# A change to a kernel

A Trainium2 kernel in Tile. Each change is traced through the code before it is run; then its result is given, and at the end why.

## The inputs

From the reference program:

~~~python
D_MODEL = 1024
BATCH = 1
SEQ = 1024
DEPTH = 2
CONV_WIDTH_MIX = D_MODEL // 2
CONV_GROUPS = 8
CONV_K = 3
DIFF_HEADS = 4
DIFF_HEAD_DIM = 64
DIFF_WIDTH = DIFF_HEADS * 2 * DIFF_HEAD_DIM
IN_WIDTH = 3 * CONV_WIDTH_MIX + 3 * DIFF_WIDTH
SPLITS = [CONV_WIDTH_MIX, 2 * CONV_WIDTH_MIX, 3 * CONV_WIDTH_MIX,
          3 * CONV_WIDTH_MIX + DIFF_WIDTH, 3 * CONV_WIDTH_MIX + 2 * DIFF_WIDTH]
Q_BLOCK = 128
ROPE_THETA = 10000.0
SUBLN_EPS = 1e-5
RWKV_HEAD = 64
RWKV_HEADS = D_MODEL // RWKV_HEAD
LORA_DECAY = 64
LORA_AAA = 64
LORA_MV = 32
LORA_GATE = 160
GN_EPS = 64e-5
D_FF = 2816
FFN_CONV_K = 3
DN_ALPHA = (2 * DEPTH) ** 0.25
DN_BETA = (8 * DEPTH) ** -0.25
LN_EPS = 1e-5
N_EVEN = (DEPTH + 1) // 2
N_ODD = DEPTH // 2
kernel_name = 'hybrid_shortconv_diffattn_rwkv7_deepnorm'
~~~

The reference program's inputs, by name, type and shape:

~~~text
x: float32 [1, 1024, 1024]
ev_w_in: float32 [1, 1024, 3072]
ev_conv_w: float32 [1, 3, 512]
ev_lam_q1: float32 [1, 64]
ev_lam_k1: float32 [1, 64]
ev_lam_q2: float32 [1, 64]
ev_lam_k2: float32 [1, 64]
ev_subln_g: float32 [1, 128]
ev_w_out: float32 [1, 1024, 1024]
rw_mix: float32 [1, 6, 1024]
rw_w_r: float32 [1, 1024, 1024]
rw_w_k: float32 [1, 1024, 1024]
rw_w_v: float32 [1, 1024, 1024]
rw_w_o: float32 [1, 1024, 1024]
rw_w0: float32 [1, 1024]
rw_w1: float32 [1, 1024, 64]
rw_w2: float32 [1, 64, 1024]
rw_a0: float32 [1, 1024]
rw_a1: float32 [1, 1024, 64]
rw_a2: float32 [1, 64, 1024]
rw_g1: float32 [1, 1024, 160]
rw_g2: float32 [1, 160, 1024]
rw_k_k: float32 [1, 1024]
rw_k_a: float32 [1, 1024]
rw_r_k: float32 [1, 16, 64]
rw_gn_g: float32 [1, 1024]
rw_gn_b: float32 [1, 1024]
rw_v0: float32 [0, 1024]
rw_v1: float32 [0, 1024, 32]
rw_v2: float32 [0, 32, 1024]
ffn_w_up: float32 [2, 1024, 5632]
ffn_conv_w: float32 [2, 3, 5632]
ffn_conv_b: float32 [2, 5632]
ffn_w_down: float32 [2, 2816, 1024]
ln1_g: float32 [2, 1024]
ln1_b: float32 [2, 1024]
ln2_g: float32 [2, 1024]
ln2_b: float32 [2, 1024]
~~~

## The kernel

This version passes the check below. Parts that the changes do not touch are left out, as marked.

~~~python
import itertools
import math
from contextlib import ExitStack
import numpy as np
import concourse.bass as bass
import concourse.tile as tile
from concourse import mybir
from concourse._compat import with_exitstack
F32 = mybir.dt.float32
F32R = mybir.dt.float32r
AF = mybir.ActivationFunctionType
ALU = mybir.AluOpType
AX = mybir.AxisListType
P = 128
T = 1024
D = 1024
KT = D // P
FF = 2816
NC = FF // P
ALPHA = 4.0 ** 0.25
LN_EPS = 1e-5
GN_EPS = 64e-5
SUB_EPS = 1e-5
LAM_INIT = 0.8 - 0.6 * math.exp(-0.0)
DECAY_C = math.exp(-0.5)
NEG = -1.0e30
AHEAD = 1500
# ... lines 28 to 37 left out
NPAR = _n
class Kern:
    def __init__(self, ctx, tc, ins, out):
# ... lines 41 to 44 left out
        self.pu = ctx.enter_context(tc.tile_pool(name="pu", bufs=40))
        self.pw = ctx.enter_context(tc.tile_pool(name="pw", bufs=6))
        self.pr = ctx.enter_context(tc.tile_pool(name="pr", bufs=2))
        self.ph = ctx.enter_context(tc.tile_pool(name="ph", bufs=2))
        self.ps = ctx.enter_context(tc.tile_pool(name="ps", bufs=4))
        self.pc = ctx.enter_context(tc.tile_pool(name="pc", bufs=1))
        self.pA = ctx.enter_context(tc.tile_pool(name="pA", bufs=2, space=bass.MemoryType.PSUM))
        self.pB = ctx.enter_context(tc.tile_pool(name="pB", bufs=4, space=bass.MemoryType.PSUM))
        self.pd = ctx.enter_context(tc.tile_pool(name="pd", bufs=1, space=bass.MemoryType.DRAM))
        self.par = self.pc.tile([P, NPAR], F32, name="par")
        nc.sync.dma_start(self.par, ins["par"])
        self.ident = self.pc.tile([P, P], F32, name="ident")
        nc.sync.dma_start(self.ident, ins["ident"])
        self.mhalf = self.pc.tile([P, 16], F32, name="mhalf")
        nc.vector.memset(self.mhalf, -0.5)
    def nm(self, s):
        self.uid += 1
        return f"{s}_{self.uid}"
    def U(self, s="u", dt=F32, shape=(P, 1024)):
        return self.pu.tile(list(shape), dt, tag="u", name=self.nm(s))
    def W(self, s="w", dt=F32R):
        return self.pw.tile([P, 1024], dt, tag="w", name=self.nm(s))
    def RAW(self, s="raw"):
        return self.pr.tile([P, 1024], F32, tag="raw", name=self.nm(s))
    def H(self, s="h"):
        return self.ph.tile([P, 512], F32, tag="h", name=self.nm(s))
    def S(self, w, s="s", tag=None, bufs=None):
        kw = {"bufs": bufs} if bufs else {}
        return self.ps.tile([P, w], F32, tag=tag or f"s{w}", name=self.nm(s), **kw)
    def A(self, s="psA"):
        return self.pA.tile([P, 1024], F32, tag="A", name=self.nm(s))
    def B(self, s="psB"):
        return self.pB.tile([P, 512], F32, tag="B", name=self.nm(s))
    def pc_(self, name, i=0):
        o, w = _cols[name]
        return self.par[:, o + i:o + i + 1]
    def split(self, raw, hi, lo):
        self.nc.scalar.copy(hi, raw)
        self.nc.vector.tensor_sub(lo, raw, hi.bitcast(F32))
    def load_split(self, src, alloc, s="w"):
        raw = self.RAW()
        self.nc.sync.dma_start(raw, src)
        hi, lo = alloc(s + "h", F32R), alloc(s + "l", F32R)
        self.split(raw, hi, lo)
        return hi, lo
    def mm3(self, ps, ah, al, bh, bl, first, last):
        nc = self.nc
        nc.tensor.matmul(ps, ah, bh, start=first, stop=False)
        nc.tensor.matmul(ps, ah, bl, start=False, stop=False)
        nc.tensor.matmul(ps, al, bh, start=False, stop=last)
    def split_half(self, src, s="x"):
        t = self.U(s, F32R)
        self.nc.scalar.copy(t[:, :512], src)
        self.nc.vector.tensor_sub(t[:, 512:], src, t[:, :512].bitcast(F32))
        return t
    def col_tile(self, ps, wh, wl, xs, h):
        for kt in range(KT):
            ks = slice(kt * P, kt * P + P)
            x = xs[h][kt]
            self.mm3(ps, wh[:, ks], wl[:, ks], x[:, :512], x[:, 512:], kt == 0, kt == KT - 1)
    def ln_stats(self, r):
        nc = self.nc
        st = self.S(12, "bst")
        for j in range(2):
            nc.vector.bn_stats(st[:, j * 6:j * 6 + 6], r[:, j * 512:j * 512 + 512])
        mv = self.S(2, "mv")
        nc.vector.bn_aggr(mv, st)
        rs = self.S(1, "rstd")
        nc.gpsimd.tensor_scalar(rs, mv[:, 1:2], 1.0, LN_EPS, ALU.mult, ALU.add)
        nc.gpsimd.tensor_tensor(rs, rs, self.mhalf[:, 0:1], op=ALU.pow)
        return mv, rs
    def ln_norm(self, r):
        mv, rs = self.ln_stats(r)
        self.nc.vector.tensor_scalar(r, r, mv[:, 0:1], rs, ALU.subtract, ALU.mult)
        return r
    def bc_row(self, src_row, scale=None):
        t = self.U("bc")
        self.nc.sync.dma_start(t, src_row.broadcast_to([P, D]))
        if scale is not None:
            self.nc.gpsimd.tensor_scalar(t, t, scale, 0.0, ALU.mult, ALU.add)
        return t
    def ln_affine(self, dst, z, gbc, bbc, eng):
        eng.tensor_tensor(dst, z, gbc, op=ALU.mult)
        eng.tensor_tensor(dst, dst, bbc, op=ALU.add)
    def to_channels(self, zs, half, gname, bname, xs=None, xf=None):
        nc = self.nc
        hs = slice(half * 512, half * 512 + 512)
        for kt in range(KT):
            ps = self.B("tp")
            for j in range(4):
                nc.tensor.transpose(ps[:, j * P:j * P + P], zs[j][:, kt * P:kt * P + P], self.ident)
            dst = xf[kt][:, hs] if xf is not None else self.H("xfull")
            nc.scalar.activation(dst, ps, AF.Identity, bias=self.pc_(bname, kt), scale=self.pc_(gname, kt))
            if xs is not None:
                x = self.U("x", F32R)
                nc.vector.tensor_copy(x[:, :512], dst)
                nc.vector.tensor_sub(x[:, 512:], dst, x[:, :512].bitcast(F32))
                xs[half].append(x)
    def ffn(self, l, xs, acc, tail):
        nc = self.nc
        wup, wdn = self.ins["wup"], self.ins["wdn"]
        groups = [list(range(2 * i, 2 * i + 2)) for i in range(9)] + [[18, 19, 20, 21]]
        bname, wname = f"f{l}b", f"f{l}w"
        for gi, grp in enumerate(groups):
            gt, wd = [], []
            for c in grp:
                wd.append(self.load_split(wdn[l, c], self.U, "wd"))
                cv = []
                for part in range(2):
                    ct = part * NC + c
                    wh, wl = self.load_split(wup[l, ct], self.W, "wu")
                    ps = self.A("up")
                    for h in range(2):
                        self.col_tile(ps[:, h * 512:h * 512 + 512], wh, wl, xs, h)
                    cc = self.U("cv")
                    nc.scalar.activation(cc, ps, AF.Identity, bias=self.pc_(bname, ct), scale=self.pc_(wname, 88 + ct))
                    nc.vector.scalar_tensor_tensor(cc[:, 1:], ps[:, :T - 1], self.pc_(wname, 44 + ct), cc[:, 1:], ALU.mult, ALU.add)
                    nc.vector.scalar_tensor_tensor(cc[:, 2:], ps[:, :T - 2], self.pc_(wname, ct), cc[:, 2:], ALU.mult, ALU.add)
                    if part == 0:
                        nc.scalar.activation(cc, cc, AF.Silu)
                    cv.append(cc)
                nc.vector.tensor_mul(cv[1], cv[0], cv[1])
                gh, gl = self.U("gh", F32R), self.U("gl", F32R)
                self.split(cv[1], gh, gl)
                gt.append((gh, gl))
            last = gi == len(groups) - 1
            n = len(grp)
            for t in range(8):
                tsl = slice(t * P, t * P + P)
                for dh in range(2):
                    ds_ = slice(dh * 512, dh * 512 + 512)
                    ps = self.B("dn")
                    for i in range(n):
                        self.mm3(ps, gt[i][0][:, tsl], gt[i][1][:, tsl], wd[i][0][:, ds_], wd[i][1][:, ds_], i == 0, i == n - 1)
                    nc.vector.tensor_add(acc[t][:, ds_], acc[t][:, ds_], ps)
                if last:
                    tail(t, acc[t])
    def make_tail(self, gi, bi, row, mode):
        nc = self.nc
        res = {"acc": [], "z": []}
        if mode == "out":
            res["g"], res["b"] = self.bc_row(row[0]), self.bc_row(row[1])
        else:
            res["g"], res["b"] = self.bc_row(row[0], ALPHA), self.bc_row(row[1], ALPHA)
        def tail(t, r):
            z = self.ln_norm(r)
            if mode == "out":
                o = self.U("o")
                self.ln_affine(o, z, res["g"], res["b"], nc.vector if t >= 5 else nc.gpsimd)
                nc.sync.dma_start(self.out[t * P:t * P + P, :], o)
                return
            if t == 0:
                if mode == "hl":
                    res["xs"] = [[], []]
                else:
                    res["xf"] = [self.U("xf") for _ in range(KT)]
            res["z"].append(z)
            an = self.U("acc")
            self.ln_affine(an, z, res["g"], res["b"], nc.gpsimd)
            if mode == "f32":
                nc.sync.dma_start(res["spill"][t], an)
            else:
                res["acc"].append(an)
            if t % 4 == 3:
                zs = res["z"][t - 3:t + 1]
                self.to_channels(zs, t // 4, gi, bi, res.get("xs"), res.get("xf"))
        return tail, res
    def out_proj(self, w, yhl, resid, tail, in_w=3):
        nc = self.nc
        ws = [self.load_split(w[kt], self.W if kt < in_w else self.U, "wo") for kt in range(KT)]
        yield
        for t in range(8):
            r = self.U("res")
            nc.sync.dma_start(r, resid[t])
            for dh in range(2):
                ds_ = slice(dh * 512, dh * 512 + 512)
                ps = self.B("op")
                for kt in range(KT):
                    yh, yl = yhl(kt, t)
                    self.mm3(ps, yh, yl, ws[kt][0][:, ds_], ws[kt][1][:, ds_], kt == 0, kt == KT - 1)
                tail(t, r, dh, ps)
            yield
    def mixer0(self):
        nc, ins = self.nc, self.ins
        xs = [[], []]
        for kt in range(KT):
            raw = self.RAW()
            nc.sync.dma_start(raw, ins["xT"][kt])
            for h in range(2):
                xs[h].append(self.split_half(raw[:, h * 512:h * 512 + 512]))
        cosT = self.U("cos")
        sinT = self.U("sin")
        mneg = self.pc.tile([P, P], F32, tag="sq", name="mneg")
        ones = self.pc.tile([P, 1], F32, name="ones")
        nc.sync.dma_start(cosT, ins["cosT"])
        nc.sync.dma_start(sinT, ins["sinT"])
        nc.sync.dma_start(mneg, ins["mneg"])
        nc.vector.memset(ones, 1.0)
        subg = self.pc.tile([P, 1], F32, name="subg")
        nc.gpsimd.tensor_scalar(subg, self.pc_("subg"), 1.0 - LAM_INIT, 0.0, ALU.mult, ALU.add)
        lamt = self.H("lam")
        lamv = lamt[:, 0:256].rearrange("p (a b) -> p a b", b=64)
        nc.sync.dma_start(lamv, ins["lam"].broadcast_to([P, 4, 64]))
        lam = self.pc.tile([P, 4], F32, name="lam")
        lp = lamt[:, 256:384].rearrange("p (a b) -> p a b", b=64)
        nc.vector.tensor_mul(lp[:, 0, :], lamv[:, 0, :], lamv[:, 1, :])
        nc.vector.tensor_mul(lp[:, 1, :], lamv[:, 2, :], lamv[:, 3, :])
        nc.vector.tensor_reduce(lam[:, 0:2], lp, axis=AX.X, op=ALU.add)
        nc.scalar.activation(lam[:, 0:2], lam[:, 0:2], AF.Exp)
        nc.vector.tensor_sub(lam[:, 2:3], lam[:, 0:1], lam[:, 1:2])
        nc.vector.tensor_scalar(lam[:, 3:4], lam[:, 2:3], 1.0, LAM_INIT, ALU.mult, ALU.add)
        win = ins["win"]
        qk = {}
        vt = {}
        ya, yb = [None] * 4, [None] * 4
        def proj_half(w, h):
            ps = self.B("pj")
            self.col_tile(ps, w[0], w[1], xs, h)
            return ps
        def qk_unit(hd, which):
            w = self.load_split(win[12 + which * 4 + hd], self.W, "wq")
            f, rot = self.U("qf"), self.U("qr")
            for h in range(2):
                ps = proj_half(w, h)
                nc.scalar.activation(f[:, h * 512:h * 512 + 512], ps, AF.Copy, scale=0.125 if which == 0 else 1.0)
                yield
            for b in range(2):
                nc.sync.dma_start(rot[b * 64:b * 64 + 32, :], f[b * 64 + 32:b * 64 + 64, :])
                nc.sync.dma_start(rot[b * 64 + 32:b * 64 + 64, :], f[b * 64:b * 64 + 32, :])
            nc.vector.tensor_mul(f, f, cosT)
            nc.vector.tensor_mul(rot, rot, sinT)
            nc.vector.tensor_add(f, f, rot)
            hi, lo = self.U("qh", F32R), self.U("ql", F32R)
            self.split(f, hi, lo)
            qk[hd, which] = (hi, lo)
            yield
        def v_unit(hd):
            w = self.load_split(win[20 + hd], self.W, "wv")
            f = self.U("vf")
            for h in range(2):
                ps = proj_half(w, h)
                nc.scalar.copy(f[:, h * 512:h * 512 + 512], ps)
                yield
            hi, lo = self.U("vh", F32R), self.U("vl", F32R)
            for h in range(2):
                ps = self.B("vt")
                for j in range(4):
                    t = h * 4 + j
                    nc.tensor.transpose(ps[:, j * P:j * P + P], f[:, t * P:t * P + P], self.ident)
                hs = slice(h * 512, h * 512 + 512)
                nc.scalar.copy(hi[:, hs], ps)
                nc.vector.tensor_sub(lo[:, hs], ps, hi[:, hs].bitcast(F32))
            vt[hd] = (hi, lo)
            yield
        def conv_unit(ct):
            w = self.load_split(win[4 + ct], self.W, "wc")
            c = self.U("cc")
            for h in range(2):
                ps = proj_half(w, h)
                nc.scalar.copy(c[:, h * 512:h * 512 + 512], ps)
                yield
            w = self.load_split(win[8 + ct], self.W, "wc")
            u = self.U("cu")
            for h in range(2):
                ps = proj_half(w, h)
                hs = slice(h * 512, h * 512 + 512)
                nc.vector.tensor_mul(u[:, hs], ps, c[:, hs])
                yield
            nc.scalar.activation(c, u, AF.Identity, scale=self.pc_("conv", 8 + ct))
            nc.vector.scalar_tensor_tensor(c[:, 1:], u[:, :T - 1], self.pc_("conv", 4 + ct), c[:, 1:], ALU.mult, ALU.add)
            nc.vector.scalar_tensor_tensor(c[:, 2:], u[:, :T - 2], self.pc_("conv", ct), c[:, 2:], ALU.mult, ALU.add)
            w = self.load_split(win[ct], self.W, "wc")
            for h in range(2):
                ps = proj_half(w, h)
                hs = slice(h * 512, h * 512 + 512)
                nc.vector.tensor_mul(c[:, hs], ps, c[:, hs])
                yield
            ya[ct] = c
        def softmax_tile(hd, i, ats, sub):
            L = (i + 1) * P
            qh, ql = qk[hd, 0]
            kh, kl = qk[hd, 1]
            zz = self.S(2, "zz")
            pm = []
            for m in range(2):
                ms = slice(m * 64, m * 64 + 64)
                qs = slice(i * P, i * P + P)
                ps = self.A("sc")
                for c0 in range(0, L, 512):
                    cs = slice(c0, min(c0 + 512, L))
                    self.mm3(ps[:, cs], qh[ms, qs], ql[ms, qs], kh[ms, cs], kl[ms, cs], True, True)
                nc.vector.tensor_add(ps[:, i * P:L], ps[:, i * P:L], mneg)
                mx = self.S(1, "mx")
                nc.vector.tensor_reduce(mx, ps[:, :L], axis=AX.X, op=ALU.max, negate=True)
                p = self.U("p")
                nc.scalar.activation(p[:, :L], ps[:, :L], AF.Exp, bias=mx, accum_out=zz[:, m:m + 1])
                pm.append(p)
            rz = self.S(2, "rz")
            nc.vector.reciprocal(rz, zz)
            nc.vector.tensor_mul(rz[:, 1:2], rz[:, 1:2], lam[:, 3:4])
            nc.vector.tensor_scalar(pm[1][:, :L], pm[1][:, :L], rz[:, 1:2], None, ALU.mult)
            nc.vector.scalar_tensor_tensor(pm[0][:, :L], pm[0][:, :L], rz[:, 0:1], pm[1][:, :L], ALU.mult, ALU.subtract)
            for g in range((i + 4) // 4):
                n = min(4, i + 1 - g * 4)
                ps = self.B("at")
                for j in range(n):
                    nc.tensor.transpose(ps[:, j * P:j * P + P], pm[0][:, (g * 4 + j) * P:(g * 4 + j + 1) * P], self.ident)
                psv = ps.rearrange("p (j q) -> p j q", q=P)[:, :n, :]
                hv = ats[0][g].rearrange("p (j q) -> p j q", q=256)[:, :n, sub * P:sub * P + P]
                lv = ats[1][g].rearrange("p (j q) -> p j q", q=256)[:, :n, sub * P:sub * P + P]
                nc.scalar.copy(hv, psv)
                nc.vector.tensor_sub(lv, psv, hv.bitcast(F32))
        def attention(hd, pump):
            ot = self.U("ot")
            yb[hd] = ot
            for qp in range(4):
                ng = (2 * qp + 1) // 4 + 1
                ats = ([self.U("ath", F32R) for _ in range(ng)], [self.U("atl", F32R) for _ in range(ng)])
                for sub in range(2):
                    softmax_tile(hd, 2 * qp + sub, ats, sub)
                    pump()
                vh, vl = vt[hd]
                ps = self.B("oT")
                nj = 2 * qp + 2
                for j in range(nj):
                    o = 0 if j < nj - 1 else P
                    js = slice(j * P, j * P + P)
                    g, b = j // 4, (j % 4) * 256
                    self.mm3(ps[:, o:256], vh[:, js], vl[:, js], ats[0][g][:, b + o:b + 256], ats[1][g][:, b + o:b + 256], j == 0, j == nj - 1)
                nc.scalar.copy(ot[:, qp * 256:qp * 256 + 256], ps[:, :256])
            sq = self.U("sq")
            nc.scalar.activation(sq, ot, AF.Square)
            ps = self.B("ss")
            for t in range(8):
                nc.tensor.matmul(ps[:, t:t + 1], sq[:, t * P:t * P + P], ones, start=True, stop=True)
            rs = self.S(8, "rs")
            nc.vector.tensor_scalar(rs, ps[:, :8], 1.0 / P, SUB_EPS, ALU.mult, ALU.add)
# ... lines 382 to 389 left out
        def seq(*gens):
            for g in gens:
                yield from g
        def run_all(g):
            for _ in g:
                pass
# ... lines 396 to 404 left out
    def token_operand(self, fs):
        ys = [[self.split_half(f[:, h * 512:h * 512 + 512], "y") for f in fs] for h in range(2)]
        def get(kt, t):
            y, o = ys[t // 4][kt], (t % 4) * P
            return y[:, o:o + P], y[:, 512 + o:512 + o + P]
        return get
    def rwkv(self, xf, then):
        nc, ins = self.nc, self.ins
# ... lines 413 to 415 left out
        der = pc.tile([P, 80], F32, name="der")
# ... lines 417 to 423 left out
        ind = pc.tile([P, 2], F32, name="ind")
        nc.sync.dma_start(ind, ins["ind"])
        blk = pc.tile([P, P], F32, tag="sq", name="blk")
        nc.sync.dma_start(blk, ins["blk"])
        msk = pc.tile([P, P], F32, name="msk")
        nc.sync.dma_start(msk, ins["msk"])
        gc = pc.tile([P, 2, 2, 2, 16], F32, name="gc")
        gateS = [pd.tile([4, P, T], F32, name=f"gateS{i}") for i in range(2)]
        rTS = [pd.tile([P, T], F32, name=f"rTS{i}") for i in range(8)]
        boS = [pd.tile([P, T], F32, name=f"boS{i}") for i in range(8)]
        xfS = [pd.tile([P, T], F32, name=f"xfS{i}") for i in range(8)]
        for kt in range(KT):
            nc.sync.dma_start(xfS[kt], xf[kt])
        bvS = [pd.tile([4, P, T], F32, name=f"bvS{i}") for i in range(2)]
        vS = [pd.tile([8, P, 512], F32, name=f"vS{i}") for i in range(2)]
        kS = [[pd.tile([4, P, 2, 512], F32, name=f"kS{q}_{i}") for i in range(2)] for q in range(4)]
        def variant(i, kt, x=None, h=None, eng=None):
            xm = self.U("xm")
            x = xf[kt] if x is None else x
            o, n = (0, T) if h is None else (h * 512, 512)
            nc.scalar.activation(xm[:, :n], x[:, o:o + n], AF.Identity, scale=onem(i * 8 + kt))
            f = 0 if o else 1
            (eng or nc.vector).scalar_tensor_tensor(xm[:, f:n], x[:, o + f - 1:o + n - 1], self.pc_("mix", i * 8 + kt), xm[:, f:n], ALU.mult, ALU.add)
            return xm
        def ahead(items, make, n=2):
            made = []
            for j in range(len(items) + n):
                if j < len(items):
                    made.append(make(items[j]))
                if j >= n:
                    yield items[j - n], made[j - n]
        def split2(src):
            t = self.U("xv", F32R)
            nc.vector.tensor_copy(t[:, :512], src)
            nc.vector.tensor_sub(t[:, 512:], src, t[:, :512].bitcast(F32))
            return t
        def spread(i, src=None):
            xs = [[], []]
            def make(kt):
                x = None
                if src is not None:
                    x = self.U("xf")
                    nc.sync.dma_start(x, src[kt])
                return variant(i, kt, x)
            for kt, xm in ahead(range(KT), make):
                for h in range(2):
                    xs[h].append(split2(xm[:, h * 512:h * 512 + 512]))
                yield
            return xs
        def lora1(steps):
            lws, pss = {}, {}
            for i, js in steps:
                for j in js:
                    lws[j] = self.W("lw", F32)
                    nc.sync.dma_start(lws[j], ins["lo1"][j])
                    pss[j] = [self.B("lo") for _ in range(2)]
            yield
            for kt, xms in ahead(range(KT), lambda kt: [variant(i, kt) for i, _ in steps]):
                for (i, js), xm in zip(steps, xms):
                    for j in js:
                        for h in range(2):
                            nc.tensor.matmul(pss[j][h], lws[j][:, kt * P:kt * P + P], xm[:, h * 512:h * 512 + 512], start=kt == 0, stop=kt == KT - 1)
                yield
            return pss
# ... lines 488 to 511 left out
        def project(xs, w, evac):
            for ct in range(8):
                wh, wl = self.load_split(w[ct], self.W, "wp")
                ps = self.A("pr")
                for h in range(2):
                    self.col_tile(ps[:, h * 512:h * 512 + 512], wh, wl, xs, h)
                    if h == 0:
                        yield
                evac(ct, ps)
                yield
        def drain(gen, n=1000):
            for _ in range(n):
                try:
                    next(gen)
                except StopIteration as e:
                    return e.value
        def r_evac(ct, ps):
            f = self.U("rT")
            nc.scalar.copy(f, ps)
            nc.sync.dma_start(rTS[ct], f)
        xs = [[], []]
        for h in range(2):
            for kt, xm in ahead(range(KT), lambda kt: variant(0, kt, h=h)):
                xs[h].append(split2(xm[:, :512]))
        lo = loras()
        for _ in project(xs, ins["wr"], r_evac):
            drain(lo, 1)
            drain(lo, 1)
        drain(lo)
        xs = drain(spread(2))
        w2a = self.load_split(ins["lo2"][2], self.W, "g2")
        raw = self.RAW()
# ... lines 544 to 560 left out
        def lora2_w(j, lo_first):
            raw = self.RAW()
            nc.sync.dma_start(raw, ins["lo2"][j])
            st, tmp = self.U("l2s", F32R), self.U("l2t", F32R)
            hi, lo = (slice(64, 128), slice(0, 64)) if lo_first else (slice(0, 64), slice(64, 128))
            nc.scalar.copy(tmp, raw)
            nc.scalar.copy(st[hi, :], raw[hi, :])
            nc.vector.tensor_sub(st[lo, :], raw[lo, :], tmp[lo, :].bitcast(F32))
            return st
# ... lines 570 to 578 left out
        def lora2(st, rows, hi, cs):
            pss = []
            for h in range(2):
                hs = slice(h * 512, h * 512 + 512)
                ps = self.B("l2")
                nc.tensor.matmul(ps, st[:, cs], hi[:, hs], start=True, stop=False)
                nc.tensor.matmul(ps, st[rows, cs], hid[rows, hs], start=False, stop=True)
                pss.append(ps)
            return pss
# ... lines 588 to 652 left out
        def k_step(ct, psk):
            if ct == 7:
                xv.append(drain(spread(3, xfS)))
            if parts:
                drain(parts[-1])
            parts.append(k_evac(ct, psk))
            drain(parts[-1], 1)
        for j, _ in enumerate(project(xs, ins["wk"], k_step)):
            if j % 2 == 0 and parts:
                drain(parts[-1], 1)
        drain(parts[-1])
        def v_evac(ct, ps):
            f = self.U("vT")
# ... lines 666 to 682 left out
        ST = pc.tile([P, 2, 256], F32, name="ST")
        nc.gpsimd.memset(ST, 0.0)
        YS = [[pd.tile([P, 1024], F32, name=f"YS{q}_{i}") for i in range(2)] for q in range(4)]
        mbc = [msk[:, j * 64:j * 64 + 64].rearrange("p (o b t) -> p o b t", o=1, b=1).broadcast_to([P, 2, 2, 64]) for j in range(2)]
        Z = [self.W("z", F32) for _ in range(2)]
        for z in Z:
            nc.gpsimd.memset(z, 0.0)
        def prepare1(q, g, u):
            XS, AR, BKT = [], [], []
            tD = pd.tile([2, 32, 32, 32], F32, name=self.nm("tD"))
# ... lines 693 to 726 left out
            G = self.U("G")
# ... lines 728 to 731 left out
            R = self.W("R", F32)
# ... lines 733 to 747 left out
            tT = pd.tile([2, 32, 16, 2, 32], F32, name=self.nm("tT"))
            tU = pd.tile([32, 32, 32], F32, name=self.nm("tU"))
# ... lines 750 to 754 left out
        def prepare2(q, g, u):
            XS, tT, tU = u["XS"], u["tT"], u["tU"]
            TT = self.U("TT")
# ... lines 758 to 763 left out
                nc.sync.dma_start(XS[s].rearrange("p (h t) -> p h t", t=64)[s * 64:s * 64 + 32, :, 0:32],
                                  tU[s * 16:s * 16 + 16].rearrange("h t j -> t h j"))
            u["TT"] = TT
            yield
            pt = self.B("mg")
            pm = self.H("pm")
            lo = [slice(64 * s, 64 * s + 32) for s in range(2)]
            hi = [slice(64 * s + 32, 64 * s + 64) for s in range(2)]
            for h in range(16):
                for s in range(2):
                    a = XS[s][:, h * 64:h * 64 + 64]
                    nc.tensor.matmul(pt[hi[s], h * 32:h * 32 + 32], a[lo[s], 32:64], a[lo[s], 0:32], start=True, stop=True)
            for s in range(2):
                nc.vector.tensor_copy(pm[hi[s], :].rearrange("p (h j a) -> p h j a", a=2, j=16), pt[hi[s], :512].rearrange("p (h a j) -> p h j a", a=2, j=16))
            yield
            pt = self.B("mg")
            for h in range(16):
                for s in range(2):
                    nc.tensor.matmul(pt[lo[s], h * 32:h * 32 + 32], pm[hi[s], h * 32:h * 32 + 32], TT[hi[s], h * 64 + 32:h * 64 + 64], start=True, stop=True)
            for s in range(2):
                nc.scalar.copy(tv[lo[s], :, 32:64], pt[lo[s], :].rearrange("p (h t) -> p h t", t=32))
            yield
            XV = []
            RB = self.U("rb")
            for s in range(2):
                pairs = kS[q][g][2 * s:2 * s + 2, :, 0, :].rearrange("i (h p) t -> p (i h) t", h=2)
                nc.sync.dma_start(XS[s][half(s), :].rearrange("p (n t) -> p n t", n=4), pairs[:, :, 0:256])
                xv = self.U("xv")
                nc.sync.dma_start(xv[half(1 - s), :].rearrange("p (c v) -> p c v", c=4),
                                  vS[g][2 * q:2 * q + 2, :, s * 256:s * 256 + 256].rearrange("t (a s) v -> s (t a) v", a=2))
                nc.sync.dma_start(RB[half(s), :].rearrange("p (n t) -> p n t", n=4), pairs[:, :, 256:512])
                XV.append(xv)
            u["XV"], u["RB"] = XV, RB
            yield
        hot = lambda: self.tc.high_priority(AHEAD)
        heads = [(n, s, half(s), ((n // 2) * 8 + (n % 2) * 4) * 64, (n // 2) * 512 + (n % 2) * 64) for n in range(4) for s in range(2)]
        def chunks(work, pump):
            ps_ = self.A("sq")
            po_ = self.B("po")
            at = []
            for w, (i, c) in enumerate(work):
                (q, g), u = units[i], U_[i]
                if c == 0:
                    u["O"] = self.U("O")
                    for s in range(2):
                        nc.scalar.copy(u["XV"][s][half(s), 0:256], ST[half(s), g, :])
                at.append((q, g, u, c, ps_[:, w * 512:w * 512 + 512], po_[:, w * 256:w * 256 + 256]))
            xss = []
            with hot():
                for q, g, u, c, ps, po in at:
                    for n, s, F, o, _ in heads:
                        nc.tensor.matmul(ps[F, n * 64:n * 64 + 64], u["XS"][s][:, o + c * 64:o + c * 64 + 64], u["XV"][s][:, c * 256 + n * 64:c * 256 + n * 64 + 64], start=True, stop=True)
                    xs = self.S(256, "xs")
                    nc.scalar.copy(xs, ps[:, 0:256])
                    xss.append(xs)
            for w, (q, g, u, c, ps, po) in enumerate(at):
                for n, s, F, _, _ in heads:
                    nc.tensor.matmul(po[F, n * 64:n * 64 + 64], u["RB"][F, n * 256 + c * 64:n * 256 + c * 64 + 64], u["XV"][s][F, c * 256 + n * 64:c * 256 + n * 64 + 64], start=w == 0 and n == 0, stop=False)
            pump()
            with hot():
                for (q, g, u, c, ps, po), xs in zip(at, xss):
                    for n, s, F, o, _ in heads:
                        nc.tensor.matmul(ps[F, 256 + n * 64:320 + n * 64], u["TT"][F, o + c * 64:o + c * 64 + 64], xs[F, n * 64:n * 64 + 64], start=True, stop=True)
                    for s in range(2):
                        nc.scalar.copy(u["XV"][s][half(s), c * 256:c * 256 + 256], ps[half(s), 256:512])
            pump()
            with hot():
                for q, g, u, c, ps, po in at:
                    if q == 3 and c == 3:
                        continue
                    for n, s, F, _, o in heads:
                        nc.tensor.matmul(ps[F, n * 64:n * 64 + 64], u["BKT"][s][:, o + c * P:o + c * P + 64], u["XV"][s][:, c * 256 + n * 64:c * 256 + n * 64 + 64], start=True, stop=True)
                    sm = self.S(256, "sm")
                    nc.vector.tensor_add(sm, ps[:, 0:256], ST[:, g, :])
                    gv = lambda F: gc[F, g, :, :, 4 * q + c:4 * q + c + 1].rearrange("p a h o -> p (a h) o").broadcast_to([F.stop - F.start, 4, 64])
                    v4 = lambda ap: ap.rearrange("p (n v) -> p n v", v=64)
                    if c < 3:
                        for s in range(2):
                            F = half(s)
                            nc.vector.tensor_tensor(v4(u["XV"][s][F, c * 256 + 256:c * 256 + 512]), v4(sm[F, :]), gv(F), op=ALU.mult)
                    eng = nc.gpsimd if c < 3 else nc.vector
                    eng.tensor_tensor(v4(ST[:, g, :]), v4(sm), gv(slice(0, P)), op=ALU.mult)
            pump()
            for w, (q, g, u, c, ps, po) in enumerate(at):
                for n, s, F, o, _ in heads:
                    nc.tensor.matmul(po[F, n * 64:n * 64 + 64], u["AR"][s][:, o + c * 64:o + c * 64 + 64], u["XV"][s][:, c * 256 + n * 64:c * 256 + n * 64 + 64], start=False, stop=w == len(at) - 1 and n == 3)
            for q, g, u, c, ps, po in at:
                nc.scalar.copy(u["O"][:, c * 256:c * 256 + 256], po)
            pump()
        def finish(q, g, O):
            bv, gt = self.RAW("bv"), self.RAW("gt")
            for t, src in ((bv, bvS), (gt, gateS)):
                nc.sync.dma_start(t.rearrange("p (i t) -> p i t", i=4), src[g][:, :, q * 256:q * 256 + 256].rearrange("i p t -> p i t"))
            Ov = O.rearrange("p (h v) -> p h v", v=64)
            mu = self.S(16, "gmu")
            nc.vector.tensor_reduce(mu, Ov, axis=AX.X, op=ALU.add)
            nc.vector.tensor_scalar(mu, mu, 1.0 / 64, None, ALU.mult)
            bc = lambda t: t.rearrange("p (h o) -> p h o", o=1).broadcast_to([P, 16, 64])
            nc.gpsimd.tensor_tensor(Ov, Ov, bc(mu), op=ALU.subtract)
            yield
            Y = self.W("Y", F32)
            nc.scalar.activation(Y, O, AF.Square)
            vr = self.S(16, "gvr")
            nc.vector.tensor_reduce(vr, Y.rearrange("p (h v) -> p h v", v=64), axis=AX.X, op=ALU.add)
            nc.vector.tensor_scalar(vr, vr, 1.0 / 64, GN_EPS, ALU.mult, ALU.add)
            nc.gpsimd.tensor_tensor(vr, vr, self.mhalf, op=ALU.pow)
            nc.gpsimd.tensor_tensor(Ov, Ov, bc(vr), op=ALU.mult)
            yield
            for i in range(2):
                pt = self.B("yt")
                for c in range(4):
                    nc.tensor.transpose(pt[:, c * P:c * P + P], O[:, c * 256 + i * P:c * 256 + i * P + P], self.ident)
                for s in range(2):
                    pr = 2 * s + i
                    kt = 4 * g + pr
                    nc.scalar.activation(Y[:, pr * 256:pr * 256 + 256].rearrange("p (c t) -> p c t", t=64), pt.rearrange("p (c s t) -> p c s t", s=2, t=64)[:, :, s, :],
                                         AF.Identity, scale=self.pc_("gng", kt), bias=self.pc_("gnb", kt))
                yield
            nc.gpsimd.tensor_tensor(Y, Y, bv, op=ALU.add)
            nc.gpsimd.tensor_tensor(Y, Y, gt, op=ALU.mult)
            nc.sync.dma_start(YS[q][g], Y)
            yield
        units = [(q, g) for q in range(4) for g in range(2)]
        n_u = len(units)
        U_ = [{} for _ in range(n_u)]
        none = iter(())
        p1 = lambda i: prepare1(*units[i], U_[i]) if i < n_u else none
        p2 = lambda i: prepare2(*units[i], U_[i]) if i < n_u else none
        def chain(*gens):
            for gen in gens:
                yield from gen
        second = p2(0)
        pre = chain(p1(0), itertools.islice(second, 3), p1(1), second)
        vgen = project(xv[0], ins["wv"], v_evac)
        for ct in range(8):
            drain(vgen, 1)
            drain(pre, 2)
            drain(vgen, 1)
            drain(pre, 1)
        drain(vgen)
        drain(pre)
        hl = {}
        def get(kt, t):
            q, g = t // 2, kt // 4
            if (q, g) not in hl:
                hi, lo = self.U("yh", F32R), self.U("yl", F32R)
                raw = lo.bitcast(F32)
                nc.sync.dma_start(raw, YS[q][g])
                self.split(raw, hi, lo)
                hl[q, g] = hi, lo
            h, l = hl[q, g]
            o = (kt % 4) * 256 + (t % 2) * P
            return h[:, o:o + P], l[:, o:o + P]
        after = then(get)
        tail = none
        for i in range(n_u + 1):
            g1, g2, tl = p1(i + 2), p2(i + 1), tail
            count = [0]
            def pump():
                p = count[0]
                count[0] += 1
                if p in (0, 4, 5, 6):
                    drain(g2, 1)
                drain(g1, 1)
                if p in (0, 2, 4, 5, 7):
                    drain(tl, 1)
                if i == n_u and p == 4:
                    drain(after, 1)
            for h in range(2):
                chunks(([(i - 1, 2 + h)] if i else []) + ([(i, h)] if i < n_u else []), pump)
                if i == n_u - 1 and h == 0:
                    drain(after, 1)
            drain(tl)
            drain(g2)
            drain(g1)
            tail = finish(*units[i - 1], U_[i - 1]["O"]) if i else none
        for _ in range(5):
            drain(tail, 1)
            drain(after, 1)
        drain(tail)
        drain(after)
def build(tc, ins, out, stop=None):
    with ExitStack() as ctx:
        k = Kern(ctx, tc, ins, out)
        nc = k.nc
        def res_tail(alpha, tail):
            def f(t, r, dh, ps):
                ds_ = slice(dh * 512, dh * 512 + 512)
                nc.vector.scalar_tensor_tensor(r[:, ds_], r[:, ds_], alpha, ps, ALU.mult, ALU.add)
                if dh == 1:
                    tail(t, r)
            return f
        y0 = k.mixer0()
        tail, r0 = k.make_tail("l0g", "l0b", (ins["lng"][0:1, :], ins["lnb"][0:1, :]), "hl")
        x = ins["x"]
        for _ in k.out_proj(ins["wout"], y0, [x[t * P:t * P + P, :] for t in range(8)], res_tail(ALPHA, tail)):
            pass
        if stop == "m0":
            for t in range(8):
                nc.sync.dma_start(out[t * P:t * P + P, :], r0["acc"][t])
            return
        if stop == "f0":
            tail, r1 = k.make_tail("l1g", "l1b", (ins["lng"][1:2, :], ins["lnb"][1:2, :]), "out")
            k.ffn(0, r0["xs"], r0["acc"], tail)
            return
        tail, r1 = k.make_tail("l1g", "l1b", (ins["lng"][1:2, :], ins["lnb"][1:2, :]), "f32")
        r1["spill"] = [k.pd.tile([P, D], F32, name=f"resS{t}") for t in range(8)]
        k.ffn(0, r0["xs"], r0["acc"], tail)
        r2 = {}
        def mix_out(get):
            tail, res = k.make_tail("l2g", "l2b", (ins["lng"][2:3, :], ins["lnb"][2:3, :]), "hl")
            yield from k.out_proj(ins["wo"], get, r1["spill"], res_tail(1.0, tail), in_w=0)
            r2.update(res)
        k.rwkv(r1["xf"], mix_out)
        if stop == "m1":
            for t in range(8):
                nc.sync.dma_start(out[t * P:t * P + P, :], r2["acc"][t])
            return
        tail, _ = k.make_tail(None, None, (ins["lng"][3:4, :], ins["lnb"][3:4, :]), "out")
        k.ffn(1, r2["xs"], r2["acc"], tail)
def pack(inputs):
    f = {n: np.asarray(v) for n, v in inputs.items()}
    o = {}
    x = f["x"][0]
    o["x"] = np.ascontiguousarray(x)
    o["xT"] = np.ascontiguousarray(x.T).reshape(KT, P, T)
    def cols(w):
        n = w.shape[1] // P
        return np.ascontiguousarray(w.reshape(KT, P, n, P).transpose(2, 1, 0, 3)).reshape(n, P, KT * P)
    o["win"] = cols(f["ev_w_in"][0])
    o["wout"] = np.ascontiguousarray(f["ev_w_out"][0]).reshape(KT, P, D)
    o["wup"] = np.stack([cols(f["ffn_w_up"][l]) for l in range(2)])
    o["wdn"] = np.ascontiguousarray(f["ffn_w_down"]).reshape(2, NC, P, D)
    for n, s in (("wr", "rw_w_r"), ("wk", "rw_w_k"), ("wv", "rw_w_v")):
        o[n] = cols(f[s][0])
    o["wo"] = np.ascontiguousarray(f["rw_w_o"][0]).reshape(KT, P, D)
    def lo1(w, reps):
        w = np.concatenate([w] * reps, axis=1)
        w = np.concatenate([w, w[:, :P - w.shape[1]]], axis=1) if w.shape[1] < P else w
        return np.ascontiguousarray(w.reshape(KT, P, P).transpose(1, 0, 2)).reshape(P, KT * P)
    g1, g2 = f["rw_g1"][0], f["rw_g2"][0]
    o["lo1"] = np.stack([lo1(f["rw_w1"][0], 2), lo1(f["rw_a1"][0], 2), lo1(g1[:, :P], 1), lo1(g1[:, P:], 4)])
    o["lo2"] = np.stack([np.concatenate([f["rw_w2"][0]] * 2), np.concatenate([f["rw_a2"][0]] * 2), g2[:P],
                         np.concatenate([g2[P:]] * 4)])
    par = np.zeros((P, NPAR), np.float32)
    def put(name, a):
        a = np.asarray(a).reshape(-1, P).T
        c, w = _cols[name]
        assert a.shape[1] == w, (name, a.shape)
        par[:, c:c + w] = a
    put("conv", f["ev_conv_w"][0])
    put("subg", f["ev_subln_g"][0])
    for l in range(2):
        put(f"f{l}w", f["ffn_conv_w"][l])
        put(f"f{l}b", f["ffn_conv_b"][l])
    put("mix", f["rw_mix"][0])
    for n, s in (("w0", "rw_w0"), ("a0", "rw_a0"), ("kk", "rw_k_k"), ("ka", "rw_k_a"), ("rk", "rw_r_k"),
                 ("gng", "rw_gn_g"), ("gnb", "rw_gn_b")):
        put(n, f[s][0])
    lng = np.stack([f["ln1_g"][0], f["ln2_g"][0], f["ln1_g"][1], f["ln2_g"][1]])
    lnb = np.stack([f["ln1_b"][0], f["ln2_b"][0], f["ln1_b"][1], f["ln2_b"][1]])
    o["lng"], o["lnb"] = lng, lnb
    for i in range(3):
        put(f"l{i}g", lng[i])
        put(f"l{i}b", lnb[i])
    o["par"] = par
    o["lam"] = np.stack([f["ev_lam_q1"][0], f["ev_lam_k1"][0], f["ev_lam_q2"][0], f["ev_lam_k2"][0]])[None]
    o["ident"] = np.eye(P, dtype=np.float32)
    pw = (10000.0 ** (np.arange(0, 64, 2) / 64.0)).astype(np.float32)
    inv = np.float32(1.0) / pw
    ang = (np.arange(T, dtype=np.float32)[:, None] * inv[None, :]).astype(np.float64)
    c, s = np.cos(ang).astype(np.float32).T, np.sin(ang).astype(np.float32).T
    o["cosT"] = np.ascontiguousarray(np.concatenate([c, c, c, c]))
    o["sinT"] = np.ascontiguousarray(np.concatenate([-s, s, -s, s]))
    i = np.arange(P)
    o["mneg"] = np.where(i[None, :] <= i[:, None], 0.0, NEG).astype(np.float32)
    o["ind"] = (i[:, None] // 64 == np.arange(2)[None, :]).astype(np.float32)
    o["blk"] = (i[:, None] // 64 == i[None, :] // 64).astype(np.float32)
    s_, t_ = i[:, None] % 64, i[None, :] % 64
    o["msk"] = np.where(i[None, :] < 64, s_ < t_, s_ <= t_).astype(np.float32)
    o["cmask"] = (np.arange(T)[None, :] % 64 != 0).astype(np.float32)
    return {n: np.ascontiguousarray(v) for n, v in o.items()}
def kernel(**inputs):
    import concourse.bacc as bacc
    from concourse.bass_utils import run_bass_kernel_spmd
    arrays = pack(inputs)
    nc = bacc.Bacc("TRN2", target_bir_lowering=False, num_devices=1)
    ins = {n: nc.dram_tensor(n, a.shape, mybir.dt.from_np(a.dtype), kind="ExternalInput").ap() for n, a in arrays.items()}
    out = nc.dram_tensor("out", (T, D), F32, kind="ExternalOutput").ap()
    with tile.TileContext(nc, schedule_with_timeline_sim=True) as tc:
        build(tc, ins, out)
    r = run_bass_kernel_spmd(nc, [arrays], core_ids=[0])
    return r.results[0]["out"].reshape(1, T, D)
~~~

## The check

Each version is built for the chip and then run in the instruction-level simulator with its race detector on. The run must end, and the outputs must be finite and agree with the reference within bounds. A version can fail by a data race, a semaphore race, a deadlock, NaN or inf, wrong values, a read of memory that it has not written, or a refusal by the build. The simulator fills memory that was never written with NaN and refuses most reads of bytes that still belong to an earlier tile. Tile gives a tile its slot at its first write; tiles of one tag take their slots in the order in which the code first writes them, while other ready work may be reordered; a deadlock over slots is found when the kernel is built.

## Change 1, to the kernel above

~~~diff
--- before.py
+++ after.py
@@ -222,8 +222,10 @@
                 for kt in range(KT):
                     yh, yl = yhl(kt, t)
                     self.mm3(ps, yh, yl, ws[kt][0][:, ds_], ws[kt][1][:, ds_], kt == 0, kt == KT - 1)
-                tail(t, r, dh, ps)
-            yield
+                    if kt % 4 == 3:
+                        if kt == KT - 1:
+                            tail(t, r, dh, ps)
+                        yield
     def mixer0(self):
         nc, ins = self.nc, self.ins
         xs = [[], []]
@@ -916,6 +918,8 @@
             return h[:, o:o + P], l[:, o:o + P]
         after = then(get)
         tail = none
+        steps = {(7, p): 1 for p in range(6, 10)}
+        steps.update({(8, p): 2 for p in range(10)})
         for i in range(n_u + 1):
             g1, g2, tl = p1(i + 2), p2(i + 1), tail
             count = [0]
@@ -927,8 +931,7 @@
                 drain(g1, 1)
                 if p in (0, 2, 4, 5, 7):
                     drain(tl, 1)
-                if i == n_u and p == 4:
-                    drain(after, 1)
+                drain(after, steps.get((i, p), 0))
             for h in range(2):
                 chunks(([(i - 1, 2 + h)] if i else []) + ([(i, h)] if i < n_u else []), pump)
                 if i == n_u - 1 and h == 0:
@@ -939,7 +942,7 @@
             tail = finish(*units[i - 1], U_[i - 1]["O"]) if i else none
         for _ in range(5):
             drain(tail, 1)
-            drain(after, 1)
+            drain(after, 3)
         drain(tail)
         drain(after)
 def build(tc, ins, out, stop=None):
~~~

### Trace

1. The diff, hunk by hunk.
 - `out_proj`: the yield after each `t` becomes a yield after `kt` 3 and after `kt` 7 of each `dh`. `tail` runs at `kt` 7, before its yield. This touches one PSUM tile of tag "B", now held over a yield.
 - `steps` is added: (7, 6..9) map to 1 and (8, 0..9) map to 2.
 - `pump`: the single advance at `i == n_u and p == 4` becomes `drain(after, steps.get((i, p), 0))`.
 - After the loop, `drain(after, 1)` becomes `drain(after, 3)`, five times. It touches the reads of `YS[q][g]` through `get`.

2. Are all products still issued? For each `dh`, `kt` 0..7 run in order with `first` at 0 and `last` at 7, and `tail(t, r, dh, ps)` is called once, after the `kt` 7 products. `mixer0`'s projection is consumed by `for _ in k.out_proj(...)`, so extra yields do nothing there. The arithmetic is unchanged.

3. Is accumulation harmed when other matmuls come between the two halves? "B" tiles are [P, 512] F32, which is 2 KiB, one bank each. The Trainium skill's PSUM page says a first matmul clears written bits over its own bank and the quadrants it writes. `po`, "yt" and "op" are separate live tiles and so separate banks. The "A" tile has two further banks. No bits of "op" are cleared by the others.

4. Can the four "B" slots jam? In trip i = 8, `po` is live through three pumps, "op" is live within a pump, and a "yt" tile is written and evacuated inside one `finish` step. That is at most three at once, and `prepare1`/`prepare2` are `none` for index 8 and above. "op" is at most one tile at a time, since dh 1 starts after dh 0's `tail`. The transposes of `to_channels` at t = 3 come at half-step 16, counted below as pump 6, where the last `po` of `chunks` has already been opened. No "B" tile of `chunks` comes after them in the code.

5. How many pumps does a trip have? `chunks` calls `pump()` four times: after the `RB` products, after the `TT` products, after the state update, and after the copy into `O`. Two calls of `chunks` give p = 0..7. The constants 8 and 9 in `steps` are never reached, which is harmless in itself. `p in (0, 2, 4, 5, 7)` gives `tl` five advances, matching this range.

6. Number the advances of `after`. The first, from `if i == n_u - 1 and h == 0`, builds the tail rows and loads the weights. It comes after p = 0..3 of i = 7, before p = 6, so the weights precede the products. Call each later advance half-step k, with t = (k-1)//4, dh = ((k-1)%4)//2, and `kt` 0..3 for odd k, 4..7 for even k.
 - i = 7: p = 6 gives k = 1, p = 7 gives k = 2.
 - i = 8: eight pumps of 2 give k = 3..18. The last is t = 4, dh 0, `kt` 4..7.
 - After the loop: trip 1 gives k = 19, 20, 21; trip 2 gives 22, 23, 24; trip 3 gives 25, 26, 27; trip 4 gives 28, 29, 30; trip 5 gives 31, 32 and the end.

7. When is each `YS[q][g]` written in the code? `finish` has five yields: after the mean subtraction, after the variance scaling, after each of the two transposed groups, and after `nc.sync.dma_start(YS[q][g], Y)`. The DMA therefore belongs to advance 5. `tail = finish(*units[i - 1], ...)` is set at the end of trip i and advanced in trip i + 1, with `drain(tl)` finishing it. So unit 5 = (2, 1) is written in trip 7, unit 6 = (3, 0) in trip 8, and unit 7 = (3, 1) only after the loop, one advance per trip.

8. Do the early reads find their data? k = 1, t = 0, `kt` 0..3: `get` forms q = 0, g = 0, unit 0, written in trip 2. k = 2: (0, 1), written in trip 3. k = 9, t = 2: q = 1, units 2 and 3, written in trips 4 and 5. k = 17 and 18, t = 4: q = 2, units 4 and 5, written in trips 6 and 7. All are in time.

9. And the reads after the loop? Trip 1 has t = 4 and the first half-step of t = 5, trip 2 has t = 5; both use q = 2, already cached in `hl`. In trip 3, k = 25 is t = 6, `kt` 0..3: q = 3, g = 0, unit 6, finished in trip 8. Then k = 26 is t = 6, `kt` 4..7: q = 3, g = 1. The pair (3, 1) is not in `hl`, so `nc.sync.dma_start(raw, YS[q][g])` is issued for `YS[3][1]`.
 At that point `tail` for unit 7 has had three advances and has reached only the first "yt" group. The write of `YS[3][1]` comes with advance 5, in trip 5.

10. Could dependency tracking repair this order? Tile derives dependencies from accesses in code order. A read traced before the write makes the write wait for the read, not the reverse. `YS[3][1]` is its own DRAM tile from `pd`, and its only printed writer is `finish`. `hl` caches the bad copy, so t = 6 and t = 7 both use it for `kt` 4..7.

11. Why did the former order hold? One advance in trip 8 did t = 0, and five after the loop did t = 1..5. Then `drain(tail)` preceded the final `drain(after)` with t = 6 and 7. The new factor 3 moves t = 6 before that point.

12. Is the "u" pool a rival fault? From trip 7 on, 16 weight tiles, 2 rows, `hl` pairs, `acc`, `z` and `x` tiles share 40 slots with unit 7's tiles. The full total depends on left-out lines of `prepare1`. `chunks` in trip 8 needs no new "u" tile, as `u["O"]` is made only for c = 0, and `finish` allocates none, so no wait on this pool by those two is visible. The total stays open but nothing printed shows a cycle.

13. Weighing. Sums, PSUM use and early reads close. The premature read of `YS[3][1]` follows from the trace order alone, so it is met on every schedule. NaN in rows 768 to 1023 would be its consequence, but the read of a never-written DRAM tile comes first. The forecast is a failure by reading unwritten memory, with a slot deadlock at build a remote alternative.

Verdict before the run: it reads memory that it has not written, or goes out of bounds (chance of passing: 3 in 100).

### Result

The version produced NaN or inf.

~~~text
NonfiniteError: YS3_1_10812 has 131072 nan elements, 100%
~~~

## Trying a fix

Step 9 found this fault: tile `YS3_1`, all 131072 = 128 x 1024 elements NaN, is its `YS[3][1]`, read at k = 26 before `finish` writes it. A repair must put that write before trip 3's advances; `drain(tail, 2)` does so and keeps the three half-steps.

~~~diff
--- before.py
+++ after.py
@@ -942,5 +942,5 @@
             tail = finish(*units[i - 1], U_[i - 1]["O"]) if i else none
         for _ in range(5):
-            drain(tail, 1)
+            drain(tail, 2)
             drain(after, 3)
         drain(tail)
~~~

The tail now makes advances 1 and 2, then 3 and 4, then 5 in trip 3, ahead of k = 25 to 27, so the copy of `YS[3][1]` follows its write. Trip 2 traces two "yt" tiles beside one open "op", within four "B" slots. The main risk is the 40 "u" slots: the earlier half-steps of trip 8 come close to filling them, and left-out lines may hold more tiles. A deadlock there was not reported by the first build. Chance of passing: 90 in 100.

The patched version passed the check.

The run confirms that the patch cures the fault: the write is now traced in trip 3, ahead of half-step 26. It was not run on a chip. The patch gives up part of the spread: `finish` ends by trip 3, so trips 4 and 5 advance only `after`. The cause's "must put that write before trip 3's advances" is too strict: half-step 25 reads `YS[3][0]` and could precede it. The forecast's count of "u" slots rests partly on left-out lines.

## Why change 1 failed

The rule is in the code: the writer must be traced before the reader, since Tile makes a later write wait for an earlier read and never the reverse. Before the change, the fifth trip after the loop traced the last write with `drain(tail, 1)`, just before its own advance of `after` for t = 5. Only t = 0 to 4 were ahead of that write, and t = 6 and 7 came in the closing `drain(after)`. A chip would be harmed too: the load would fetch whatever that DRAM held.

The trace in hindsight. The cause and place were right, but the form of failure that the trace named first was not the one reported. Step 9 decided it. Step 11 has the older order right, but its mention of `drain(tail)` should not be read as the guard: advance 5 in trip 5 had already traced the write, and the closing `drain(tail)` only ended the generator. The guard was one advance of `after` per trip.

Step 13 is false where it forecasts "a failure by reading unwritten memory": the run reported NaN. Its order holds, since the message names the scratch tile and not a later result. Other counts hold on recount: eight pumps per trip, half-steps 3 to 18 in trip 8, unit 6 written in trip 8.

Step 12 rested partly on left-out lines of `prepare1`. The doubt it left about slots is settled for both versions: the failing one was built and simulated, and the patched version passed.

To carry over. When a change alters how many steps a consumer generator takes beside its producer, number the advances of both and check that each DRAM scratch tile's write is traced before its first read, above all for the last unit.
